# A change to a kernel

A Trainium2 kernel in raw Bass. Each change is traced through the code before it is run; then its result is given, and at the end why.

## The inputs

From the reference program:

~~~python
D_MODEL = 1024
BATCH = 1
SEQ = 512
DEPTH = 1
DEC_BATCH = 8
DEC_SEQ = 1
PAST_LEN = 2048
PAGE_SIZE = 128
HEAD_DIM = 64
D_MIX = D_MODEL
GROUP_W = D_MIX // 4
C_CONV = GROUP_W
H_NSA = GROUP_W // HEAD_DIM
H_MOBA = GROUP_W // HEAD_DIM
C_POOL = GROUP_W
CONV_W = 31
L_CMP = 32
CMP_STRIDE = 16
L_SEL = 64
N_SEL = 16
WINDOW = 512
MOBA_BLOCK = 256
MOBA_TOPK = 3
POOL_WINDOWS = (2, 4, 8, 16)
POOL_GROUPS = len(POOL_WINDOWS)
POOL_GW = C_POOL // POOL_GROUPS
POOL_MAX = max(POOL_WINDOWS)
D_FF = 4 * D_MODEL
ALPHA = (2 * DEPTH) ** 0.25
BETA = (8 * DEPTH) ** -0.25
LN_EPS = 1e-5
Q_CHUNK = 64
WIN_QBLOCK = 128
ATTN_SCALE = HEAD_DIM ** -0.5
N_CONV_IN = 2 * C_CONV
N_NSA_Q = H_NSA * HEAD_DIM
N_NSA_KV = 6 * HEAD_DIM
N_NSA_G = 3 * H_NSA
N_MOBA_IN = 3 * H_MOBA * HEAD_DIM
N_POOL_IN = C_POOL
N_IN = N_CONV_IN + N_NSA_Q + N_NSA_KV + N_NSA_G + N_MOBA_IN + N_POOL_IN
IN_SPLITS = tuple(int(s) for s in np.cumsum([N_CONV_IN, N_NSA_Q, N_NSA_KV, N_NSA_G, N_MOBA_IN]))
~~~

The reference program's inputs, by name, type and shape:

~~~text
x_prompt: float32 [1, 512, 1024]
x_sample: float32 [8, 1, 1024]
cache_moba_kv: float32 [1, 160, 128, 2, 4, 64]
cache_nsa_kv: float32 [1, 160, 128, 4, 64]
state_nsa_win: float32 [1, 8, 512, 2, 64]
state_conv: float32 [1, 8, 30, 256]
state_pool: float32 [1, 8, 15, 256]
page_table: int32 [8, 16]
w_in: float32 [1, 1024, 2188]
conv_dw: float32 [1, 31, 256]
conv_dw_b: float32 [1, 256]
conv_ln_g: float32 [1, 256]
conv_ln_b: float32 [1, 256]
conv_pw: float32 [1, 256, 256]
nsa_cmp_pos: float32 [1, 2, 32, 64]
nsa_cmp_w1: float32 [1, 2, 2048, 64]
nsa_cmp_w2: float32 [1, 2, 64, 64]
pool_w: float32 [1, 4, 64, 64]
pool_scale: float32 [1, 256]
w_out: float32 [1, 1024, 1024]
ln1_g: float32 [1, 1024]
ln1_b: float32 [1, 1024]
w_up: float32 [1, 1024, 4096]
w_down: float32 [1, 4096, 1024]
ln2_g: float32 [1, 1024]
ln2_b: float32 [1, 1024]
~~~

## The kernel

This version passes the check below. Parts that the changes do not touch are left out, as marked.

~~~python
import concourse.bass as bass
from concourse import mybir
from contextlib import ExitStack
import numpy as np
F32 = mybir.dt.float32
F32R = mybir.dt.float32r
BF16 = mybir.dt.bfloat16
I32 = mybir.dt.int32
ALU = mybir.AluOpType
ACT = mybir.ActivationFunctionType
AX = mybir.AxisListType
P = 128
D = 1024
KT = D // P
# ... lines 15 to 20 stand in the diff
NCHUNK = 128
NCMP = NCHUNK - 1
NCMP_P = T // 16 - 1
NSELB = 33
CW = 31
ALPHA = 2.0 ** 0.25
# ... lines 27 to 31 left out
S_CMP, S_Q, S_KSEL, S_KWIN, S_V, S_GATE, S_CA, S_CG, S_PO, S_MQ, S_MK, S_MV = 0, 1, 3, 4, 5, 6, 7, 9, 11, 13, 15, 17
NSLOT = 19
PANEL_SLOT = [S_CMP, S_CA, S_CA + 1, S_CG, S_CG + 1, S_Q, S_Q + 1, S_PO, S_PO + 1, S_MQ, S_MQ + 1,
              S_GATE, S_KSEL, S_V, S_MK, S_MK + 1, S_MV, S_MV + 1]
NSA_PANEL = PANEL_SLOT.index(S_Q + 1)
N_IN_PANELS = len(PANEL_SLOT)
GATE_PANEL = PANEL_SLOT.index(S_GATE)
NGATE = 12
# ... lines 40 to 42 left out
OUT0 = N_IN_PANELS
FFN = []
for _kind, _g in (("up", 0), ("up", 1), ("down", 0), ("up", 2), ("down", 1), ("up", 3), ("down", 2), ("down", 3)):
    FFN += [(_kind, _g, _n) for _n in range(KT)]
FF0 = OUT0 + KT
N_PANELS = FF0 + len(FFN)
# ... lines 49 to 53 left out
V_DW, V_DWB, V_CG, V_CB, V_PS, V_G1, V_B1, V_G2, V_B2, V_POS, V_W2, V_PW, V_PO = (
    0, 62, 64, 66, 68, 70, 78, 86, 94, 102, 134, 198, 710)
NVEC = 966
# ... lines 57 to 66 left out
    kind, t, j = COLS[n]
# ... lines 68 to 76 left out
def timeline():
    tl = [("load_x", 0), ("load_panel", 1), ("load_small", 0), ("load_panel", 2), ("load_w1", 0)]
    tl += [("split", 0)]
    tl += [("xsplit", k) for k in range(KT)]
    def panel(i, mid=()):
        out = []
        if i + 1 < N_PANELS and i + 1 != OUT0:
            out.append(("split", i + 1))
        if i + NRAW < N_PANELS and (i >= OUT0 or i + NRAW < OUT0):
            out.append(("load_panel", i + NRAW))
        out.append(("mm", i))
        out += list(mid)
        out.append(("evac", i))
        return out
# ... lines 91 to 105 left out
    M = lambda lo, hi: [s for u in range(lo, hi) for s in (("mu", u), ("mp", u - 1))]
# ... lines 107 to 109 left out
    for i in range(N_IN_PANELS):
# ... lines 111 to 144 left out
        if i == 14:
            tl += [("csc", 0), ("zcols", 0), ("win", 0), ("mu", 0)]
    tl += [("out_z", 0)]
# ... lines 148 to 152 left out
    for b in range(B + 1):
        side += [PAD] * PADS[4] + [("spv", b)] + ([("load_panel", OUT0 + b - 1)] if 1 <= b <= NRAW else [])
    side += [("split", OUT0), ("mpv", 0), ("fin", 0)]
    groups = [[("row", NR0 + n)] for n in range(NR - NR0)]
    groups[0].append(("lse", 0))
    for n in range(NC + 1):
        groups.append(([("cq", n)] if n < NC else []) + ([("lse", 1)] if n == 1 else [])
                      + ([("cv", n - 1)] if n else []) + ([("ao", out_of(n - 1))] if n and COL_LAST[n - 1] else []))
# ... lines 161 to 175 stand in the diff
        ACC.append(("mm", _s[1]))
    if _s[0] in ("pool", "cmean", "cvar"):
        ACC.append(_s)
    if _s[0] == "cpw":
# ... lines 180 to 193 stand in the diff
    return sum(reader(k) == r for k in ACC[:ACC_NO[key] + 1])
USES = [[], [], [], []]
for _s in [s for s in TL if s[0] in ("zrow", "vrow", "csc", "ctr", "cimp", "win", "mu", "mp", "stat", "back", "spv", "mpv", "fin", "lse")]:
    _k, _n = _s
    _banks = {"csc": (0,), "ctr": (1,), "cimp": (0, 1), "win": (0, 1), "back": (0, 1), "fin": (0, 1)}.get(_k, ())
# ... lines 199 to 216 left out
def build(nc, a, o):
    ctx = ExitStack()
    with ctx:
        def sem(name):
            return ctx.enter_context(nc.semaphore(name))
        at = [16512]
        def place(name, shape, dt=F32, offset=None):
            size = 4
            for s in shape[1:]:
                size *= s
            if offset is None:
                offset = at[0]
                at[0] += (size + 31) // 32 * 32
            return nc.alloc_sbuf_tensor_at(name, shape, dt, offset=offset)
        o_xres = at[0]
        xres = place("xres", [P, KT, NT])
        o_op = at[0]
        opH = place("opH", [P, KT, NT], F32R)
        opL = place("opL", [P, KT, NT], F32R)
# ... lines 236 to 239 left out
        o_z = at[0]
# ... lines 241 to 248 left out
        winV = place("winV", [P, B, 4, HD], F32, o_a + 8192)
        PT = place("PT", [P, 2, 2, T], F32, o_a + 16384)
        moba_hi = place("moba_hi", [P, 2, 4, 512], F32, o_a + 24576)
# ... lines 252 to 265 stand in the diff
        pa = place("pa", [P, T], F32, o_m + 10496)
        pb = place("pb", [P, NT], F32, o_m + 12544)
        sp = place("sp", [P, 2, B, 16], F32, o_m + 14624)
# ... lines 269 to 276 left out
        vec = place("vec", [P, NVEC])
# ... lines 278 to 290 left out
        bias = place("bias", [P, 1])
# ... lines 292 to 300 left out
        mean1024 = place("mean1024", [P, P])
# ... lines 302 to 304 left out
        epsc = onesc[:, 1:2]
# ... lines 306 to 332 left out
        psum = ctx.enter_context(nc.psum_tensor("psum", [P, 8, 512], F32))
        def acc(key):
            p = PAIR[ACC_NO[key]]
            return psum[:, 2 * p:2 * p + 2, :]
        def read(eng, key):
            eng.wait_ge(acc_read[reader(key)], nread(key))
        def bank_read(eng, k, step):
            eng.wait_ge(bfree[k], nth(k, step) + 1)
        raw_in = [sem(f"raw_in{i}") for i in range(NRAW)]
        xk_in = [sem(f"x_in{k}") for k in range(KT)]
        x_in, small_in, w1_in, ids_in = sem("x_in"), sem("small_in"), sem("w1_in"), sem("ids_in")
        nsa_in = [sem(f"nsa_in{i}") for i in range(2)]
        moba_in = [sem(f"moba_in{i}") for i in range(4)]
        win_in, selv_in, state_in = sem("win_in"), sem("selv_in"), sem("state_in")
        out_state, out_z, out_y, out_early, out_conv, out_rows = (
            sem("out_state"), sem("out_z"), sem("out_y"), sem("out_early"), sem("out_conv"), sem("out_rows"))
        xh_done, xl_done = sem("xh_done"), sem("xl_done")
        h_done, l_done, mm_done = sem("h_done"), sem("l_done"), sem("mm_done")
        acc_read = [sem("acc_read_by_scalar"), sem("acc_read_by_vector")]
        const_done = sem("const_done")
        vch, ach, pch, vtap, vln = sem("vector_chain"), sem("scalar_chain"), sem("gpsimd_chain"), sem("tap_done"), sem("ln_scaled")
        bias_in = sem("bias_in")
        xc_done, cmp_mm, cmp_t1, cmp_u, cmp_th, hid_done, kv_mm, kc_done = (
            sem("xc_done"), sem("cmp_mm"), sem("cmp_t1"), sem("cmp_u"), sem("cmp_th"), sem("hid_done"), sem("kv_mm"), sem("kc_done"))
# ... lines 357 to 387 stand in the diff
        def _(sp_):
            def load_panel(i):
                if i >= NRAW:
                    sp_.wait_ge(l_done, i - NRAW + 1)
                if OUT0 <= i < OUT0 + NRAW:
                    sp_.wait_ge(spv_mm, i - OUT0 + 1)
# ... lines 394 to 401 left out
            def load_unit(q):
                for p, v in enumerate(pages(q * 4, 4)):
                    sp_.dma_start(moba_ring[q % 4][:, p, :],
                                  a["moba_pages"][bass.ds(v, 1)].rearrange("a p n -> (a p) n")).then_inc(moba_in[q % 4], 16)
            for kind, n, *part in TL:
                if kind == "load_panel":
                    load_panel(n)
                elif kind == "load_x" and n == 0:
                    for k in range(KT):
                        sp_.dma_start(xres[:, k, :], a["xT"][:, k, :]).then_inc(xk_in[k], 16)
                        if k == 0:
                            load_panel(0)
                elif kind == "load_small":
                    sp_.dma_start(page_ids[:, :], a["page_table"]).then_inc(ids_in, 16)
                    sp_.dma_start(cst[:, :], a["consts"]).then_inc(small_in, 16)
                    sp_.dma_start(vec[:, :], a["vecs"]).then_inc(small_in, 16)
# ... lines 418 to 442 left out
                elif kind == "out_conv":
# ... lines 444 to 446 left out
                    sp_.wait_ge(pool_d, 1)
                    sp_.dma_start(o["pool_sample"], sp[:, :, :, :]).then_inc(out_conv, 16)
                elif kind == "load_lo":
                    sp_.wait_ge(conv_done, 1)
                    sp_.wait_ge(cpw_mm, 2)
                    sp_.wait_ge(pool_mm, 2)
# ... lines 453 to 455 left out
                elif kind == "out_z":
                    read(sp_, ("mm", N_IN_PANELS - 1))
                    sp_.dma_start(o["z_ksel"], zT[0:HD, S_KSEL, :]).then_inc(out_z, 16)
                    sp_.dma_start(o["z_kwin"], zT[0:HD, S_KWIN, :]).then_inc(out_z, 16)
                    sp_.dma_start(o["z_v"], zT[:, S_V, :]).then_inc(out_z, 16)
                    sp_.dma_start(o["z_moba"], zT[:, S_MK:S_MK + 4, :]).then_inc(out_z, 16)
# ... lines 462 to 465 left out
                elif kind == "mp" and n + 4 < MU:
                    sp_.wait_ge(mp_mm, n + 1)
                    load_unit(n + 4)
                elif kind == "selv" and n % 2 == 0:
                    if n == 0:
                        sp_.wait_ge(mm_done, N_IN_PANELS)
                    for p, v in enumerate(pages(4 * n, 4), 4 * n):
                        sp_.dma_start(selV[p // PAGES][:, p % PAGES, :],
                                      a["selv_pages"][bass.ds(v, 1)].rearrange("a p n -> (a p) n")).then_inc(selv_in, 16)
                elif kind == "stat" and n == 0:
                    sp_.wait_ge(mp_mm, MU - 3)
                    for p, v in enumerate(pages((B - 1) * PAGES, PAGES)):
                        sp_.dma_start(selV[B - 1][:, p, :],
                                      a["selv_pages"][bass.ds(v, 1)].rearrange("a p n -> (a p) n")).then_inc(selv_in, 16)
                elif kind == "load_x" and n == 1:
                    sp_.wait_ge(st_mm, B)
# ... lines 482 to 490 stand in the diff
            sp_.wait_ge(out_early, 32)
            sp_.wait_ge(out_conv, 48)
# ... lines 493 to 495 left out
        def _(pe):
            mm = nc.tensor.matmul
            def acc_wait(key):
                n = ACC_NO[key]
# ... lines 500 to 505 stand in the diff
            def panel(i, q=0, parts=1):
                key = ("mm", i)
                out = acc(key)
                if q == 0:
                    acc_wait(key)
                    pe.wait_ge(l_done, i + 1)
                M = P
                if i < N_IN_PANELS:
                    xh, xl = opH, opL
                    if i == GATE_PANEL:
                        M = NGATE
                elif i < FF0:
                    xh, xl = opH, opL
# ... lines 519 to 525 stand in the diff
                s = i % NW
                order = MIX_ORDER if OUT0 <= i < FF0 else range(KT)
                for t, k in list(enumerate(order))[q * KT // parts:(q + 1) * KT // parts]:
                    if i == OUT0:
                        pe.wait_ge(mixl, t + 1)
# ... lines 531 to 537 stand in the diff
                        a_h = wH[:, s].rearrange("p a b -> p (a b)")[:, k * NGATE:(k + 1) * NGATE]
# ... lines 539 to 545 stand in the diff
            def compress(rhs, n):
                for kv in range(2):
                    for r in range(8):
# ... lines 549 to 551 left out
            def cmp_kv(idx, n):
# ... lines 553 to 555 left out
                mm(psum[0:HD, 5, 0:n], vec[0:HD, V_W2:V_W2 + HD], hu[0:HD, 0, 0:n], start=True, stop=True)
                mm(psum[0:n, 5, 256:256 + HD], hu[HD:P, 0, 0:n], vec[HD:P, V_W2:V_W2 + HD], start=True, stop=True).then_inc(kv_mm, 1)
# ... lines 558 to 565 left out
            def row(n):
# ... lines 567 to 570 left out
                elif n == 0:
                    pe.wait_ge(gate_t, 1)
                    pe.wait_ge(vn_done, 1)
# ... lines 574 to 624 left out
            def pv(n):
# ... lines 626 to 633 left out
                for e in range(2):
# ... lines 635 to 637 left out
                    else:
                        src, off = {"sel": (0, 0), "win": (0, HD), "moba": (1 + t, base)}[kind]
# ... lines 640 to 649 left out
            for step in TL:
# ... lines 651 to 803 left out
                elif kind == "spv":
                    if n < B:
# ... lines 806 to 810 left out
                        nc.tensor.transpose(psum[:, 2, 0:P], Pwin[:, n, :], ident).then_inc(st_mm, 1)
# ... lines 812 to 828 left out
                    mm(out, wnew[:, 2, b, :], zs[:, 2, HD:P], start=False, stop=(b == B - 1), skip_group_check=True).then_inc(spv_mm, 1)
                elif kind == "mpv":
                    bank(1, step)
                    bank(2, step)
                    pe.wait_ge(md_done, 1)
# ... lines 834 to 844 left out
                    last.then_inc(mpv_mm, 1)
                elif kind == "fin":
                    bank(0, step)
                    bank(1, step)
                    pe.wait_ge(fin_o, 1)
                    bank_read(pe, 2, ("mpv", 0))
                    for k, src in ((0, On), (1, Om)):
# ... lines 852 to 876 stand in the diff
            steps = [0]
            def chain(ins):
                steps[0] += 1
                ins.then_inc(ach, 1)
                act.wait_ge(ach, steps[0])
            def zview(ap):
                return ap.rearrange("p (a b) -> p a b", a=2)
            up_no = 0
            for step in TL:
                kind, n, *part = step
                if kind == "xsplit":
                    act.wait_ge(xk_in[n], 16)
                    fn(opH[:, n, :], xres[:, n, :], ACT.Copy).then_inc(xh_done, 1)
                elif kind == "split":
                    act.wait_ge(raw_in[n % NRAW], 16 * (n // NRAW + 1))
                    if n >= NW:
                        act.wait_ge(mm_done, n - NW + 1)
                    if n in (OUT0, OUT0 + 1):
                        act.wait_ge(spv_mm, B - 1)
                    m = KT * (NGATE if n == GATE_PANEL else P)
                    fn(wH[:, n % NW].rearrange("p a b -> p (a b)")[:, 0:m], raw[:, n % NRAW, 0:m], ACT.Copy).then_inc(h_done, 1)
                elif kind == "evac" and n < N_IN_PANELS:
                    act.wait_ge(mm_done, n + 1)
                    slot, src = PANEL_SLOT[n], acc(("mm", n))[:, :, 0:HALF]
# ... lines 901 to 914 left out
                    last.then_inc(acc_read[0], 1)
# ... lines 916 to 1019 left out
                elif kind == "win":
                    bank_read(act, 0, step)
                    bank_read(act, 1, step)
                    fn(Pwin[:, :, :], Pwin[:, :, :], ACT.Exp).then_inc(win_exp, 1)
                elif kind == "mu":
                    u = n
                    if u < MU:
                        act.wait_ge(mmax, u + 1)
                        if u == 0:
                            act.wait_ge(out_early, 32)
                        if u >= 2:
                            act.wait_ge(mt_mm, u - 1)
                        fn(Pm[:, u % 2, :], psum[:, 0, 0:P], ACT.Exp, bias=nmM[:, u:u + 1],
                           accum_out=lM[:, u:u + 1]).then_inc(bfree[0], 1)
                elif kind == "comb" and n == 0:
                    act.wait_ge(comb_sub, 1)
                    fn(sm[:, 0:NGATE], zs[:, 0, 0:NGATE], ACT.Tanh, scale=0.5)
                    fn(eb[:, 2].rearrange("p h s -> p (h s)"), eb[:, 2].rearrange("p h s -> p (h s)"), ACT.Exp).then_inc(comb_exp, 1)
                elif kind == "back":
                    act.wait_ge(back_mm, 1)
                    fn(Wt[:, :, :], psum[:, 0, 0:13 * B].rearrange("p (s b) -> p s b", b=B), ACT.Copy).then_inc(bfree[0], 1)
                    fn(g0, psum[:, 1, 0:2], ACT.Copy).then_inc(bfree[1], 1)
                elif kind == "spv" and n < B:
                    act.wait_ge(st_mm, n + 1)
                    if n >= 2:
                        act.wait_ge(spv_mm, n - 1)
                    fn(PTw[:, n % 2, :, :], psum[:, 2, 0:P].rearrange("p (j h) -> p j h", j=4)[:, :, 0:H], ACT.Copy).then_inc(bfree[2], 1)
                elif kind == "fin":
                    act.wait_ge(fin_mm, 1)
                    for h in range(H):
                        base = HD * (h % 2)
                        last = fn(zT[base:base + HD, S_Q + h // 2, T:NT],
                                  psum[0:HD, 0, 0:256].rearrange("p (b x) -> p b x", x=32)[:, :, h], ACT.Copy)
                    last.then_inc(bfree[0], 1)
                elif kind == "msplit":
                    if n == 0:
                        act.wait_ge(mm_done, N_IN_PANELS)
                        read(act, ACC[NACC1 - 1])
                    if n == 4:
                        act.wait_ge(o_done, len(OUTS_OF))
                        bank_read(act, 0, ("fin", 0))
                        bank_read(act, 1, ("fin", 0))
                    k = MIX_ORDER[n]
# ... lines 1063 to 1093 stand in the diff
            def chain(ins):
                steps[0] += 1
                ins.then_inc(pch, 1)
                pool.wait_ge(pch, steps[0])
            for buf, value in ((mean1024[:, :], 1.0 / D), (mean256[:, :], 1.0 / 256), (onesc, 1.0), (epsc, EPS),
                               (QNa[:, :, :], 0.0), (QNb[:, :, :], 0.0), (QM[:, :, :, :], 0.0)):
                nc.gpsimd.memset(buf, value).then_inc(const_done, 1)
            up_no = 0
            for kind, n, *part in TL:
                if kind == "pdiff":
                    read(pool, ("mm", PANEL_SLOT.index(S_PO + 1)))
# ... lines 1105 to 1111 left out
                    else:
                        pool.wait_ge(pool_mm, 1)
                    def double(dst, src, w):
                        copy(dst[:, 0:w], src[:, 0:w])
                        chain(tt(dst[:, w:T], src[:, w:T], src[:, 0:T - w], ALU.add))
# ... lines 1117 to 1122 left out
                    for lo, s in ((0, pa), (HD, pb)):
                        q = slice(lo, lo + HD)
                        tt(pb[q, 0:16], s[q, 0:16], cst[q, C_INVC + 16 * n:C_INVC + 16 * n + 16], ALU.mult)
                        chain(nc.gpsimd.tensor_scalar(pb[q, 16:T], s[q, 16:T], cst[q, C_INVW + n:C_INVW + n + 1], None, ALU.mult))
                    for lo, w in ((0, w0), (HD, w1_)):
                        rows = slice(lo, lo + HD)
                        chain(copy(pb[rows, T:NT], sp[rows, n, :, 15]))
                        for k in range(1, w):
# ... lines 1131 to 1142 stand in the diff
                    up_no += 1
        @block.vector
        def _(dve):
            tt, ts, stt, red = nc.vector.tensor_tensor, nc.vector.tensor_scalar, nc.vector.scalar_tensor_tensor, nc.vector.tensor_reduce
            steps = [0]
            def chain(ins):
                steps[0] += 1
                ins.then_inc(vch, 1)
                dve.wait_ge(vch, steps[0])
            def zview(ap):
                return ap.rearrange("p (a b) -> p a b", a=2)
            def spread(ap, m):
                return ap.unsqueeze(len(ap.shape)).to_broadcast(list(ap.shape) + [m])
# ... lines 1156 to 1162 stand in the diff
                if kind == "xsplit":
                    dve.wait_ge(xh_done, n + 1)
                    tt(opL[:, n, :], xres[:, n, :], opH[:, n, :].bitcast(F32), ALU.subtract).then_inc(xl_done, 1)
                elif kind == "split":
                    dve.wait_ge(h_done, n + 1)
                    m = KT * (NGATE if n == GATE_PANEL else P)
                    tt(wL[:, n % NW].rearrange("p a b -> p (a b)")[:, 0:m], raw[:, n % NRAW, 0:m],
                       wH[:, n % NW].rearrange("p a b -> p (a b)")[:, 0:m].bitcast(F32), ALU.subtract).then_inc(l_done, 1)
                elif kind == "cmpp" or kind == "nsa":
                    idx = 0 if kind == "cmpp" else n + 1
                    m = NCMP if idx else NCMP_P
                    if idx == 0:
                        read(dve, ("mm", 0))
# ... lines 1176 to 1180 left out
                        nc.vector.tensor_copy(xc[:, :, :, 32:34], vec[:, V_POS:V_POS + 32].rearrange("p (k r h) -> p k r h", k=2, r=8)).then_inc(xc_done, 1)
# ... lines 1182 to 1188 left out
                    if kind == "nsa":
# ... lines 1190 to 1195 left out
                        tt(Psel[:, n, :].rearrange("p (s r) -> p s r", s=8), s, spread(nmS[:, n, :], HD), ALU.add).then_inc(ssel_sub, 1)
# ... lines 1197 to 1199 left out
                    stt(hu[:, 0, 0:m], hu[:, 1, 0:m], 1.0, hu[:, 2, 0:m], ALU.add, ALU.mult).then_inc(hid_done, 1)
# ... lines 1201 to 1437 left out
                elif kind == "back":
# ... lines 1439 to 1448 left out
                    last.then_inc(md_done, 1)
                elif kind == "spv" and n < B:
                    dve.wait_ge(st_mm, n + 1)
                    if n >= 2:
                        dve.wait_ge(spv_mm, n - 1)
# ... lines 1454 to 1460 left out
                elif kind == "mpv":
                    dve.wait_ge(spv_mm, B)
# ... lines 1463 to 1466 left out
                    last.then_inc(fin_o, 1)
                    dve.wait_ge(mpv_mm, 1)
                    tt(newV[:, :, :].rearrange("p c (h d) -> p c h d", h=H), psum[:, 1, :].rearrange("p (c h d) -> p c h d", c=2, h=H),
                       spread_at(spread(cst[:, C_HM:C_HM + H], HD), 1, 2), ALU.mult).then_inc(bfree[1], 1)
                    bank_read(dve, 1, step)
                    chain(red(Om[:, :, :], newV[:, :, :].rearrange("p c (h d) -> p c d h", h=H), AX.X, ALU.add))
                    tt(Om[:, :, :], Om[:, :, :], psum[:, 2, 0:P].rearrange("p (c d) -> p c d", c=2), ALU.add).then_inc(bfree[2], 1)
                elif kind == "fin":
                    dve.wait_ge(fin_mm, 1)
# ... lines 1476 to 1480 left out
                elif kind == "msplit":
                    dve.wait_ge(mixh, n + 1)
                    k = MIX_ORDER[n]
                    tt(opL[:, k, :], zT[:, MIX_SLOT[k], :], opH[:, k, :].bitcast(F32), ALU.subtract).then_inc(mixl, 1)
                elif kind == "evac" and OUT0 <= n < FF0:
                    dve.wait_ge(mm_done, n + 1)
                    dve.wait_ge(x_in, 16)
                    x = zview(xres[:, n - OUT0, :])
                    stt(x, x, ALPHA, acc(("mm", n))[:, :, 0:HALF], ALU.mult, ALU.add).then_inc(acc_read[1], 1)
# ... lines 1490 to 1527 stand in the diff
    w_in = x["w_in"][0]
    c0 = np.cumsum([0, 512, 256, 384, 12, 768, 256])
    kv, mo = c0[2], c0[4]
    r = lambda lo, n=P: list(range(lo, lo + n))
    cols = {S_CMP: r(kv), S_KSEL: r(kv + 128, 64) + r(kv + 256, 64), S_V: r(kv + 192, 64) + r(kv + 320, 64)}
    for t in range(2):
        cols[S_Q + t] = r(c0[1] + t * P)
        cols[S_CA + t] = r(c0[0] + t * P)
        cols[S_CG + t] = r(c0[0] + 256 + t * P)
        cols[S_PO + t] = r(c0[5] + t * P)
        for s, base in ((S_MQ, 0), (S_MK, 256), (S_MV, 512)):
            cols[s + t] = r(mo + base + t * P)
    def panel(w, rows, c):
        return w[rows][:, c].reshape(KT, P, len(c)).transpose(1, 0, 2)
# ... lines 1542 to 1544 left out
    for kind, g, n in FFN:
# ... lines 1546 to 1560 left out
    vec = np.zeros((P, NVEC), np.float32)
# ... lines 1562 to 1586 left out
    last = 16 * np.arange(NCMP_P) + 31
# ... lines 1588 to 1618 left out
def kernel(**inputs):
# ... lines 1620 to 1633 left out
    up = lambda v: np.ascontiguousarray(v)
# ... lines 1635 to 1643 left out
~~~

## The check

Each version is built for the chip and then run in the instruction-level simulator with its race detector on. The run must end, and the outputs must be finite and agree with the reference within bounds. A version can fail by a data race, a semaphore race, a deadlock, NaN or inf, wrong values, a read of memory that it has not written, or a refusal by the build. The simulator fills memory that was never written with NaN and refuses most reads of bytes that still belong to an earlier tile.

## Change 1, to the kernel above

~~~diff
--- before.py
+++ after.py
@@ -15,6 +15,7 @@
 T, B = 512, 8
 NT = T + B
 HALF = NT // 2
+NX = NT + 2
 H, HD = 4, 64
 PAGE, PAGES = 128, 16
 NPOOL = 160
@@ -161,15 +162,30 @@
     tl += spread(groups, side)
     tl += [("load_x", 1)]
     tl += [("msplit", q) for q in range(4, KT)]
+    def tail(n, m):
+        out = {1: [("xsum", n)]}.get(m, [])
+        out = out + [("pre", n, k) for k in {2: (3, 4), 3: (5,), 4: (6, 7)}.get(m, ())]
+        return out + [("xs", n, k) for k in {2: (0,), 3: (1, 2), 4: (3, 4), 5: (5,), 6: (6,), 7: (7,)}.get(m, ())]
     for i in range(OUT0, FF0):
-        tl += panel(i, [("mean", 0, i - OUT0 - 1)] if i > OUT0 else [])
-    tl += [("mean", 0, KT - 1), ("ln", 0)]
+        tl += panel(i, [("smean", 0)] if i == OUT0 + 2 else []) + tail(0, i - OUT0)
     for i in range(FF0, N_PANELS):
         k = i - (N_PANELS - KT)
-        tl += panel(i, [("mean", 1, k - 1)] if k > 0 else [])
-    tl += [("mean", 1, KT - 1), ("ln", 1)]
+        step = panel(i, [("smean", 1)] if k == 2 else [])
+        if i == FF0:
+            at_ = step.index(("evac", i))
+            step[at_:at_] = [("ln", 0), ("split", i + 2), ("lnv", 0)]
+        if i == FF0 + 1:
+            step.remove(("split", i + 1))
+        tl += step + (tail(1, k) if k >= 0 else [])
+        if i - FF0 < KT:
+            tl.append(("x1", i - FF0))
+        if 0 <= i - FF0 - 2 < KT:
+            tl.append(("x1a", i - FF0 - 2))
+    tl += [("ln", 1), ("lnv", 1), ("y", 0)]
     return tl
 TL = timeline()
+Y_POOL_SUB = (3, 4, 5, 6, 7)
+Y_ORDER = range(KT)
 ACC = []
 for _s in TL:
     if _s[0] == "mm" and (len(_s) == 2 or _s[2] == 0):
@@ -180,14 +196,13 @@
         ACC += [("cpw", 0), ("cpw", 1)]
 NACC1 = ACC.index(("mm", OUT0))
 NACC0 = ACC.index(("mm", 14))
-PAIR = [1 if NACC0 <= n < NACC1 else n % 2 for n in range(len(ACC))]
+NACCF = ACC.index(("mm", FF0))
+PAIR = [1 if NACC0 <= n < NACC1 else n % 2 if n < NACCF else (0, 1, 3)[(n - NACCF) % 3] for n in range(len(ACC))]
 ACC_NO = {k: n for n, k in enumerate(ACC)}
 def reader(key):
     kind, n = key
     if kind == "mm":
-        if OUT0 <= n < FF0 or (n >= FF0 and FFN[n - FF0][0] == "down"):
-            return 1
-        return 0
+        return int(n >= OUT0)
     return {"pool": 0, "cmean": 1, "cvar": 0, "cpw": 0}[kind]
 def nread(key):
     r = reader(key)
@@ -252,14 +267,23 @@
         moba_ring = [moba_lo[:, 0], moba_lo[:, 1], moba_hi[:, 0], moba_hi[:, 1]]
         selV = [place(f"selV{b}", [P, PAGES, HD], F32, o_raw + b * PAGES * HD * 4 if b < B - 1 else o_m) for b in range(B)]
         WB = place("WB", [B, 13, P], F32, o_op + 2 * NT * 4)
-        hidH = [place(f"hidH{g}", [P, KT, NT], F32R, o_z + g * 2 * KT * NT * 4) for g in range(2)]
-        hidL = [place(f"hidL{g}", [P, KT, NT], F32R, o_z + (2 * g + 1) * KT * NT * 4) for g in range(2)]
-        o_after_hid = o_z + 4 * KT * NT * 4
+        hidH = [place(f"hidH{g}", [P, KT, NT], F32R, (o_z, o_op)[g]) for g in range(2)]
+        hidL = [place(f"hidL{g}", [P, KT, NT], F32R, (o_z, o_op)[g] + KT * NT * 4) for g in range(2)]
+        oxH = place("oxH", [P, KT, NX], F32R, o_z + 2 * KT * NT * 4)
+        oxL = place("oxL", [P, KT, NX], F32R, o_z + 2 * KT * NT * 4 + KT * NX * 4)
+        o_after_hid = o_z + 2 * KT * NT * 4 + 2 * KT * NX * 4
         relu = place("relu", [P, 2, NT], F32, o_after_hid)
         hsq = place("hsq", [P, 2, NT], F32, o_after_hid + 2 * NT * 4)
         sqb = place("sqb", [P, 2, NT], F32, o_after_hid + 4 * NT * 4)
         std = place("std", [P, NT], F32, o_after_hid + 6 * NT * 4)
         lnt = place("lnt", [P, 4, NT], F32, o_after_hid + 7 * NT * 4)
+        xsum, qsum, dmul, dmean = (lnt[:, q, :] for q in range(4))
+        def centred(eng, n, k):
+            if k < 3:
+                eng.wait_ge(ln_d, 3 * n + k + 1)
+            else:
+                read(eng, ("mm", (OUT0, N_PANELS - KT)[n] + k))
+        wcol = place("wcol", [P, 3, 2], F32, o_after_hid + 11 * NT * 4)
         zc = place("zc", [P, 2, CW - 1 + T], F32, o_m)
         sc = place("sc", [P, 2, B, CW], F32, o_m + 4352)
         yc = place("yc", [P, 2, NT], F32, o_m + 6336)
@@ -357,31 +381,30 @@
         qn_done, qm_done = sem("qn_done"), sem("qm_done")
         ssel_mm, ssel_sub, ssel_exp = sem("ssel_mm"), sem("ssel_sub"), sem("ssel_exp")
         glu_done, conv_done = sem("glu_done"), sem("conv_done")
-        zr_mm, zr_done, zc_mm, vn_done, gate_t, gate_done = sem("zr_mm"), sem("zr_done"), sem("zc_mm"), sem("vn_done"), sem("gate_t"), sem("gate_done")
+        zr_mm, zc_mm, vn_done, gate_t, gate_done = (
+            sem("zr_mm"), sem("zc_mm"), sem("vn_done"), sem("gate_t"), sem("gate_done"))
         qk_done, max_done, exp_done, sum_done, ln_done, x_done, xt_mm, xth_done, cq_done, cexp_done, pv_done, o_done, pick_done = (
             sem("qk_done"), sem("max_done"), sem("exp_done"), sem("sum_done"), sem("log_done"), sem("shift_done"), sem("shift_t"),
             sem("shift_h"), sem("cq_done"), sem("cexp_done"), sem("pv_done"), sem("o_done"), sem("pick_done"))
-        pool_d, pool_mm, pool_done = sem("pool_d"), sem("pool_mm"), sem("pool_done")
-        cm_mm, cd_done, csq_done, cv_mm, cstd, cn_done, cth, cact, cpw_mm, cpw_done = (
-            sem("cm_mm"), sem("cd_done"), sem("csq_done"), sem("cv_mm"), sem("cstd"), sem("cn_done"), sem("cth"),
-            sem("cact"), sem("cpw_mm"), sem("cpw_done"))
+        pool_d, pool_mm = sem("pool_d"), sem("pool_mm")
+        cm_mm, csq_done, cv_mm, cn_done, cth, cact, cpw_mm = (
+            sem("cm_mm"), sem("csq_done"), sem("cv_mm"), sem("cn_done"), sem("cth"), sem("cact"), sem("cpw_mm"))
         bfree = [sem(f"bank_free{k}") for k in range(4)]
-        csc_mm, csc_sub, csc_exp, csc_done, ctr_mm, ctr_done, cimp_mm, sel_done = (
-            sem("csc_mm"), sem("csc_sub"), sem("csc_exp"), sem("csc_done"), sem("ctr_mm"), sem("ctr_done"),
-            sem("cimp_mm"), sem("sel_done"))
-        win_mm, win_sub, win_exp, win_l = sem("win_mm"), sem("win_sub"), sem("win_exp"), sem("win_l")
-        ms_mm, mmax, mexp, mt_mm, mpt, mp_mm, om_done = (
-            sem("ms_mm"), sem("mmax"), sem("mexp"), sem("mt_mm"), sem("mpt"), sem("mp_mm"), sem("om_done"))
-        stat_mm, stat_done, comb_sub, comb_exp, wb_done, back_mm, back_done = (
-            sem("stat_mm"), sem("stat_done"), sem("comb_sub"), sem("comb_exp"), sem("wb_done"), sem("back_mm"),
-            sem("back_done"))
-        pscaled, st_mm, spt, spt2, spv_mm, md_done, mpv_mm, fin_o, fin_mm, fin_done = (
-            sem("pscaled"), sem("st_mm"), sem("spt"), sem("spt2"), sem("spv_mm"), sem("md_done"), sem("mpv_mm"),
-            sem("fin_o"), sem("fin_mm"), sem("fin_done"))
+        csc_mm, csc_exp, csc_done, ctr_mm, ctr_done, cimp_mm = (
+            sem("csc_mm"), sem("csc_exp"), sem("csc_done"), sem("ctr_mm"), sem("ctr_done"), sem("cimp_mm"))
+        win_mm, win_exp, win_l = sem("win_mm"), sem("win_exp"), sem("win_l")
+        ms_mm, mmax, mt_mm, mp_mm, om_done = (
+            sem("ms_mm"), sem("mmax"), sem("mt_mm"), sem("mp_mm"), sem("om_done"))
+        stat_mm, comb_sub, comb_exp, wb_done, back_mm = (
+            sem("stat_mm"), sem("comb_sub"), sem("comb_exp"), sem("wb_done"), sem("back_mm"))
+        pscaled, st_mm, spv_mm, md_done, mpv_mm, fin_o, fin_mm = (
+            sem("pscaled"), sem("st_mm"), sem("spv_mm"), sem("md_done"), sem("mpv_mm"), sem("fin_o"), sem("fin_mm"))
         mixh, mixl = sem("mixh"), sem("mixl")
-        xr_done = sem("xr_done")
         ln_mm, ln_d, ln_sq, lnv_mm, ln_std, ln_n, ln_h, ln_l = (
             sem("ln_mm"), sem("ln_d"), sem("ln_sq"), sem("lnv_mm"), sem("ln_std"), sem("ln_n"), sem("ln_h"), sem("ln_l"))
+        xsum_done, smean_mm, dsum_done, qsum_done, ln_dm, ln_dsq, ln_var, ln_r, ln_c, ln_e, ln_m, up_t, wcol_done, ln_pre = (
+            sem("xsum_done"), sem("smean_mm"), sem("dsum_done"), sem("qsum_done"), sem("ln_dm"), sem("ln_dsq"), sem("ln_var"), sem("ln_r"),
+            sem("ln_c"), sem("ln_e"), sem("ln_m"), sem("up_t"), sem("wcol_done"), sem("ln_pre"))
         relu_done, sq_done, hidh_done, hid_l_done = sem("relu_done"), sem("sq_done"), sem("hidh_done"), sem("hid_l_done")
         block = ctx.enter_context(nc.Block())
         @block.sync
@@ -482,9 +505,9 @@
                     sp_.dma_start(xres[:, :, :], a["xT"]).then_inc(x_in, 16)
                 elif kind == "ln" and n == 0:
                     sp_.dma_start(o["win_sample"][:, 0:T - 1, :], a["state_win"][:, 1:T, :]).then_inc(out_state, 16)
-                elif kind == "ln" and n == 1:
-                    for k in range(KT):
-                        sp_.wait_ge(ln_n, KT + k + 1)
+                elif kind == "y":
+                    for k in Y_ORDER:
+                        sp_.wait_ge(ln_n, KT + Y_ORDER.index(k) + 1)
                         sp_.dma_start(o["y"][:, k, :], xres[:, k, :]).then_inc(out_y, 16)
             sp_.wait_ge(out_state, 16)
             sp_.wait_ge(out_z, 16 * 4)
@@ -500,6 +523,8 @@
                 last = [m for m in range(n) if PAIR[m] == PAIR[n]]
                 if last:
                     read(pe, ACC[last[-1]])
+                if n == NACCF + 2:
+                    pe.wait_ge(ln_var, 1)
                 if n >= NACC1 and n < NACC1 + 2:
                     for k in range(4):
                         pe.wait_ge(bfree[k], len(USES[k]))
@@ -519,7 +544,7 @@
                 else:
                     kind, g, n = FFN[i - FF0]
                     if kind == "up":
-                        xh, xl = opH, opL
+                        xh, xl = oxH, oxL
                     else:
                         xh, xl = hidH[g % 2], hidL[g % 2]
                         pe.wait_ge(hid_l_done, (g + 1) * KT)
@@ -531,7 +556,7 @@
                     if i == 0:
                         pe.wait_ge(xl_done, k + 1)
                     if i == FF0:
-                        pe.wait_ge(ln_l, k + 1)
+                        pe.wait_ge(ln_l, k + 2)
                     if M == P:
                         a_h, a_l = wH[:, s, k, :], wL[:, s, k, :]
                     else:
@@ -539,7 +564,8 @@
                         a_l = wL[:, s].rearrange("p a b -> p (a b)")[:, k * NGATE:(k + 1) * NGATE]
                     for j, (w, x) in enumerate(((a_h, xh), (a_h, xl), (a_l, xh))):
                         for hf in range(2):
-                            last = mm(out[0:M, hf, 0:HALF], w, x[:, k, hf * HALF:(hf + 1) * HALF],
+                            cols = NX - HALF if hf and x.shape[2] == NX else HALF
+                            last = mm(out[0:M, hf, 0:cols], w, x[:, k, hf * HALF:hf * HALF + cols],
                                       start=(t == 0 and j == 0), stop=(t == KT - 1 and j == 2))
                 if q == parts - 1:
                     last.then_inc(mm_done, 1)
@@ -852,25 +878,31 @@
                         for c in range(2):
                             last = nc.tensor.transpose(psum[0:HD, k, c * P:(c + 1) * P], src[:, c, :], ident)
                     last.then_inc(fin_mm, 1)
-                elif kind == "mean":
-                    k = part[0]
-                    m = ("mm", (OUT0 if n == 0 else N_PANELS - KT) + k)
-                    read(pe, m)
-                    if n == 0 and k == 0:
+                elif kind == "smean":
+                    if n == 0:
                         pe.wait_ge(cexp_done, NC)
                         pe.wait_ge(o_done, len(OUTS_OF))
+                    else:
+                        pe.wait_ge(ln_c, 1)
+                    pe.wait_ge(xsum_done, n + 1)
                     for hf in range(2):
-                        last = mm(psum[:, 4 + hf, 0:HALF], mean1024[:, :], xres[:, k, hf * HALF:(hf + 1) * HALF],
-                                  start=(k == 0), stop=(k == KT - 1))
-                    if k == KT - 1:
-                        last.then_inc(ln_mm, 1)
+                        last = mm(psum[:, 4 + hf, 0:HALF], mean1024[:, :], xsum[:, hf * HALF:(hf + 1) * HALF], start=True, stop=True)
+                    last.then_inc(smean_mm, 1)
                 elif kind == "ln":
-                    for k in range(KT):
-                        pe.wait_ge(ln_sq, n * KT + k + 1)
+                    if n == 1:
+                        read(pe, ACC[max(m for m in range(len(ACC)) if PAIR[m] == 3)])
+                    for bank0, buf, last_tile, done, sig in ((4, xsum, xres[:, KT - 1, :], dsum_done, ln_mm), (6, qsum, sqb[:, (KT - 1) % 2, :], qsum_done, lnv_mm)):
+                        pe.wait_ge(done, KT - 1 + n * (KT - 2))
                         for hf in range(2):
-                            last = mm(psum[:, 6 + hf, 0:HALF], mean1024[:, :], sqb[:, k % 2, hf * HALF:(hf + 1) * HALF],
-                                      start=(k == 0), stop=(k == KT - 1))
-                        last.then_inc(lnv_mm, 1)
+                            last = mm(psum[:, bank0 + hf, 0:HALF], mean1024[:, :], buf[:, hf * HALF:(hf + 1) * HALF], start=True, stop=(n == 0))
+                        if n == 1:
+                            if bank0 == 4:
+                                centred(pe, 1, KT - 1)
+                            else:
+                                pe.wait_ge(ln_sq, 2 * KT)
+                            for hf in range(2):
+                                last = mm(psum[:, bank0 + hf, 0:HALF], mean1024[:, :], last_tile[:, hf * HALF:(hf + 1) * HALF], start=False, stop=True)
+                        last.then_inc(sig, 1)
         @block.scalar
         def _(act):
             fn = nc.scalar.activation
@@ -1063,31 +1095,41 @@
                     fn(opH[:, k, :], zT[:, MIX_SLOT[k], :], ACT.Copy).then_inc(mixh, 1)
                 elif kind == "evac" and n >= FF0 and FFN[n - FF0][0] == "up":
                     g, m = FFN[n - FF0][1:]
-                    act.wait_ge(mm_done, n + 1)
-                    if up_no >= 2:
-                        act.wait_ge(hid_l_done, up_no - 1)
-                    chain_to = nread(("mm", n))
-                    fn(zview(relu[:, up_no % 2, :]), acc(("mm", n))[:, :, 0:HALF], ACT.Relu).then_inc(acc_read[0], 1)
-                    act.wait_ge(acc_read[0], chain_to)
+                    act.wait_ge(up_t, up_no + 1)
+                    fn(relu[:, up_no % 2, :], relu[:, up_no % 2, :], ACT.Relu, bias=wcol[:, up_no % 3, 0:1], scale=-1.0).then_inc(relu_done, 1)
+                    act.wait_ge(relu_done, up_no + 1)
                     if m == 0 and g >= 2:
                         act.wait_ge(mm_done, FF0 + FFN.index(("down", g - 2, KT - 1)) + 1)
                     fn(hidH[g % 2][:, m, :], relu[:, up_no % 2, :], ACT.Square).then_inc(hidh_done, 1)
                     up_no += 1
-                elif kind == "ln":
-                    for k in range(KT):
-                        act.wait_ge(ln_d, n * KT + k + 1)
-                        if k >= 2:
-                            act.wait_ge(lnv_mm, n * KT + k - 1)
-                        fn(sqb[:, k % 2, :], xres[:, k, :], ACT.Square).then_inc(ln_sq, 1)
-                    act.wait_ge(lnv_mm, (n + 1) * KT)
-                    fn(zview(std[:, :]), psum[:, 6:8, 0:HALF], ACT.Sqrt, bias=epsc).then_inc(ln_std, 1)
-                    for k in range(KT):
-                        act.wait_ge(vln, n * KT + k + 1)
-                        b = vec[:, (V_B1, V_B2)[n] + k:(V_B1, V_B2)[n] + k + 1]
-                        if n == 0:
-                            fn(opH[:, k, :], lnt[:, k % 4, :], ACT.Identity, bias=b).then_inc(ln_h, 1)
-                        else:
-                            fn(xres[:, k, :], lnt[:, k % 4, :], ACT.Identity, bias=b).then_inc(ln_n, 1)
+                elif kind == "xs":
+                    k = part[0]
+                    if k == 0 and n == 0:
+                        act.wait_ge(out_z, 16 * 4)
+                        act.wait_ge(smean_mm, 1)
+                        fn(oxH[:, :, NT], vec[:, V_B1:V_B1 + KT], ACT.Copy)
+                        fn(oxH[:, :, NT + 1], vec[:, V_G1:V_G1 + KT], ACT.Copy).then_inc(ln_h, 1)
+                    centred(act, n, k)
+                    if n == 0:
+                        fn(oxH[:, k, 0:NT], xres[:, k, :], ACT.Copy, scale=vec[:, V_G1 + k:V_G1 + k + 1]).then_inc(ln_h, 1)
+                    if k >= 2:
+                        act.wait_ge(qsum_done, n * (KT - 1) + max(k - 2, 1))
+                    fn(sqb[:, k % 2, :], xres[:, k, :], ACT.Square).then_inc(ln_sq, 1)
+                elif kind == "lnv":
+                    act.wait_ge(ln_mm, n + 1)
+                    fn(zview(dmul), psum[:, 4:6, 0:HALF], ACT.Square).then_inc(ln_dsq, 1)
+                    fn(zview(dmean), psum[:, 4:6, 0:HALF], ACT.Copy).then_inc(ln_c, 1)
+                    act.wait_ge(ln_var, n + 1)
+                    fn(std[:, :], std[:, :], ACT.Sqrt, bias=epsc).then_inc(ln_std, 1)
+                elif kind == "x1a":
+                    act.wait_ge(ln_m, n + 1)
+                    fn(xres[:, n, :], xres[:, n, :], ACT.Identity, bias=vec[:, V_B1 + n:V_B1 + n + 1],
+                       scale=vec[:, V_G1 + n:V_G1 + n + 1]).then_inc(ln_n, 1)
+                elif kind == "y":
+                    for q, k in enumerate(Y_ORDER):
+                        act.wait_ge(vln, 4 + q)
+                        fn(xres[:, k, :], xres[:, k, :], ACT.Identity, bias=vec[:, V_B2 + k:V_B2 + k + 1],
+                           scale=vec[:, V_G2 + k:V_G2 + k + 1]).then_inc(ln_n, 1)
         @block.gpsimd
         def _(pool):
             steps = [0]
@@ -1131,12 +1173,37 @@
                             chain(tt(pb[rows, T:NT], pb[rows, T:NT], sp[rows, n, :, 15 - k], ALU.add))
                     chain(nc.gpsimd.tensor_scalar(pb[:, T:NT], pb[:, T:NT], cst[:, C_INVW + n:C_INVW + n + 1], None, ALU.mult))
                     tt(pb[:, :], pb[:, :], x, ALU.subtract).then_inc(pool_d, 1)
-                if kind == "ln" and n == 0:
-                    for k in range(KT):
-                        pool.wait_ge(vln, k + 1)
-                        nc.gpsimd.tensor_scalar(xres[:, k, :], lnt[:, k % 4, :], vec[:, V_B1 + k:V_B1 + k + 1], None, ALU.add).then_inc(ln_n, 1)
+                if kind == "xsum":
+                    if n == 1:
+                        pool.wait_ge(ln_mm, 1)
+                    read(pool, ("mm", (OUT0, N_PANELS - KT)[n] + 1))
+                    nc.gpsimd.tensor_tensor(xsum, xres[:, 0, :], xres[:, 1, :], ALU.add).then_inc(xsum_done, 1)
+                elif kind == "xs" and 1 <= part[0] < KT - n:
+                    k = part[0]
+                    centred(pool, n, k)
+                    if k > 1:
+                        pool.wait_ge(dsum_done, n * (KT - 1) + k - 1)
+                    nc.gpsimd.tensor_tensor(xsum, xres[:, 0, :] if k == 1 else xsum, xres[:, k, :], ALU.add).then_inc(dsum_done, 1)
+                    pool.wait_ge(ln_sq, n * KT + k + 1)
+                    if k > 1:
+                        pool.wait_ge(qsum_done, n * (KT - 1) + k - 1)
+                    nc.gpsimd.tensor_tensor(qsum, sqb[:, 0, :] if k == 1 else qsum, sqb[:, k % 2, :], ALU.add).then_inc(qsum_done, 1)
+                elif kind == "x1":
+                    if n == 0:
+                        pool.wait_ge(ln_c, 1)
+                        pool.wait_ge(ln_r, 1)
+                        pool.wait_ge(ln_l, KT + 1)
+                        pool.wait_ge(ln_sq, KT)
+                    nc.gpsimd.tensor_tensor(xres[:, n, :], xres[:, n, :], dmean, ALU.subtract).then_inc(ln_e, 1)
+                    pool.wait_ge(ln_e, n + 1)
+                    nc.gpsimd.tensor_tensor(xres[:, n, :], xres[:, n, :], std[:, :], ALU.mult).then_inc(ln_m, 1)
+                elif kind == "y":
+                    pool.wait_ge(ln_c, 2)
+                    pool.wait_ge(ln_sq, 2 * KT)
+                    for q, k in enumerate(Y_POOL_SUB):
+                        nc.gpsimd.tensor_tensor(xres[:, k, :], xres[:, k, :], dmean, ALU.subtract).then_inc(ln_e, 1)
                 elif kind == "evac" and n >= FF0 and FFN[n - FF0][0] == "up":
-                    read(pool, ("mm", n))
+                    pool.wait_ge(relu_done, up_no + 1)
                     if up_no >= 2:
                         pool.wait_ge(hid_l_done, up_no - 1)
                     nc.gpsimd.tensor_tensor(hsq[:, up_no % 2, :], relu[:, up_no % 2, :], relu[:, up_no % 2, :], ALU.mult).then_inc(sq_done, 1)
@@ -1156,7 +1223,7 @@
             def spread_at(ap, axis, m):
                 shape = list(ap.shape)
                 return ap.unsqueeze(axis).to_broadcast(shape[:axis] + [m] + shape[axis:])
-            up_no = 0
+            up_no = hid_no = 0
             taps = 0
             for step in TL:
                 kind, n, *part = step
@@ -1490,38 +1557,78 @@
                 elif kind == "evac" and n >= FF0:
                     fkind, g, m = FFN[n - FF0]
                     if fkind == "up":
-                        dve.wait_ge(sq_done, up_no + 1)
-                        dve.wait_ge(hidh_done, up_no + 1)
-                        tt(hidL[g % 2][:, m, :], hsq[:, up_no % 2, :], hidH[g % 2][:, m, :].bitcast(F32), ALU.subtract).then_inc(hid_l_done, 1)
+                        src, buf = acc(("mm", n)), relu[:, up_no % 2, :]
+                        dve.wait_ge(mm_done, n + 1)
+                        if up_no == 0:
+                            dve.wait_ge(ln_r, 1)
+                        nc.vector.tensor_copy(wcol[:, up_no % 3, :], src[:, 1, HALF:HALF + 2]).then_inc(wcol_done, 1)
+                        tt(zview(buf), src[:, :, 0:HALF], zview(std[:, :]), ALU.mult).then_inc(acc_read[1], 1)
+                        read(dve, ("mm", n))
+                        dve.wait_ge(wcol_done, up_no + 1)
+                        stt(buf, dmul, wcol[:, up_no % 3, 1:2], buf, ALU.mult, ALU.subtract).then_inc(up_t, 1)
                         up_no += 1
-                    else:
+                    if hid_no < up_no - (fkind == "up"):
+                        dve.wait_ge(sq_done, hid_no + 1)
+                        dve.wait_ge(hidh_done, hid_no + 1)
+                        hg, hm_ = [(g_, m_) for k_, g_, m_ in FFN if k_ == "up"][hid_no]
+                        tt(hidL[hg % 2][:, hm_, :], hsq[:, hid_no % 2, :], hidH[hg % 2][:, hm_, :].bitcast(F32), ALU.subtract).then_inc(hid_l_done, 1)
+                        hid_no += 1
+                    if fkind == "down":
                         dve.wait_ge(mm_done, n + 1)
                         dve.wait_ge(acc_read[1], nread(("mm", n)) - 1)
                         if g == 0 and m == 0:
                             dve.wait_ge(ln_n, KT)
                         x = zview(xres[:, m, :])
                         stt(x, x, ALPHA if g == 0 else 1.0, acc(("mm", n))[:, :, 0:HALF], ALU.mult, ALU.add).then_inc(acc_read[1], 1)
-                elif kind == "ln":
-                    G = (V_G1, V_G2)[n]
-                    dve.wait_ge(ln_mm, n + 1)
-                    read(dve, ("mm", FF0 - 1 if n == 0 else N_PANELS - 1))
-                    for k in range(KT):
-                        tt(zview(xres[:, k, :]), zview(xres[:, k, :]), psum[:, 4:6, 0:HALF], ALU.subtract).then_inc(ln_d, 1)
+                elif kind == "pre":
+                    k = part[0]
+                    dve.wait_ge(smean_mm, n + 1)
+                    if n == 0:
+                        dve.wait_ge(x_in, 16)
+                    stt(zview(xres[:, k, :]), psum[:, 4:6, 0:HALF], -4.0 / ALPHA if n == 0 else -4.0, zview(xres[:, k, :]), ALU.mult, ALU.add).then_inc(ln_pre, 1)
+                    dve.wait_ge(ln_pre, n * 5 + k - 2)
+                elif kind == "xs":
+                    k = part[0]
+                    dve.wait_ge(smean_mm, n + 1)
+                    if k < 3:
+                        read(dve, ("mm", (OUT0, N_PANELS - KT)[n] + k))
+                        stt(zview(xres[:, k, :]), psum[:, 4:6, 0:HALF], -4.0, zview(xres[:, k, :]), ALU.mult, ALU.add).then_inc(ln_d, 1)
+                    if n == 0:
+                        if k == 0:
+                            dve.wait_ge(out_z, 16 * 4)
+                            dve.wait_ge(ln_h, 1)
+                            for q, at_ in enumerate((V_B1, V_G1)):
+                                last = tt(oxL[:, :, NT + q], vec[:, at_:at_ + KT], oxH[:, :, NT + q].bitcast(F32), ALU.subtract)
+                            last.then_inc(ln_l, 1)
+                        dve.wait_ge(ln_h, k + 2)
+                        centred(dve, n, k)
+                        stt(oxL[:, k, 0:NT], xres[:, k, :], vec[:, V_G1 + k:V_G1 + k + 1], oxH[:, k, 0:NT].bitcast(F32),
+                            ALU.mult, ALU.subtract).then_inc(ln_l, 1)
+                elif kind == "lnv":
+                    dve.wait_ge(lnv_mm, n + 1)
+                    dve.wait_ge(ln_dsq, n + 1)
+                    tt(zview(std[:, :]), psum[:, 6:8, 0:HALF], zview(dmul), ALU.subtract).then_inc(ln_var, 1)
+                    if n == 1:
+                        dve.wait_ge(ln_c, 2)
+                        dve.wait_ge(ln_sq, 2 * KT)
+                        for k in (0, 1, 2):
+                            tt(zview(xres[:, k, :]), zview(xres[:, k, :]), psum[:, 4:6, 0:HALF], ALU.subtract).then_inc(vln, 1)
                     dve.wait_ge(ln_std, n + 1)
-                    dve.wait_ge(ln_sq, (n + 1) * KT)
-                    dve.wait_ge(ln_d, (n + 1) * KT)
-                    chain(nc.vector.reciprocal(std[:, :], std[:, :]))
-                    for k in range(KT + 2):
-                        if k < KT:
-                            if k >= 4:
-                                dve.wait_ge(ln_n, n * KT + k - 3)
-                                if n == 0:
-                                    dve.wait_ge(ln_h, k - 3)
-                            stt(lnt[:, k % 4, :], xres[:, k, :], vec[:, G + k:G + k + 1], std[:, :], ALU.mult, ALU.mult).then_inc(vln, 1)
-                        if k >= 2 and n == 0:
-                            dve.wait_ge(ln_h, k - 1)
-                            dve.wait_ge(ln_n, k - 1)
-                            tt(opL[:, k - 2, :], xres[:, k - 2, :], opH[:, k - 2, :].bitcast(F32), ALU.subtract).then_inc(ln_l, 1)
+                    if n == 0:
+                        chain(nc.vector.reciprocal(std[:, :], std[:, :]))
+                        dve.wait_ge(ln_c, 1)
+                        tt(dmul, dmean, std[:, :], ALU.mult).then_inc(ln_r, 1)
+                        dve.wait_ge(ln_r, 1)
+                    else:
+                        nc.vector.reciprocal(std[:, :], std[:, :]).then_inc(ln_r, 1)
+                        dve.wait_ge(ln_r, 2)
+                elif kind == "y":
+                    for k in Y_ORDER:
+                        if k in Y_POOL_SUB:
+                            dve.wait_ge(ln_e, KT + Y_POOL_SUB.index(k) + 1)
+                        else:
+                            dve.wait_ge(vln, 3)
+                        tt(xres[:, k, :], xres[:, k, :], std[:, :], ALU.mult).then_inc(vln, 1)
 def layouts(x):
     f = lambda v: np.ascontiguousarray(v)
     xT = np.concatenate([x["x_prompt"].reshape(T, D), x["x_sample"].reshape(B, D)], 0).T
~~~

### Trace

1. The hunks in order.
 - `NX = NT + 2` = 522 columns.
 - Timeline: `tail` adds `xsum`, `pre`, `xs`; `smean` rides on the third panel; `ln`, `lnv` move inside panel FF0; `x1`, `x1a`, `y` are new.
 - `PAIR` rotates (0, 1, 3) from FF0; `reader` gives Vector every panel from OUT0.
 - SBUF: `hidH/hidL[1]` move to `o_op`; new `oxH`, `oxL`, `wcol`; `xsum, qsum, dmul, dmean` alias `lnt`.
 - Semaphores: unused ones dropped, fourteen added.
 - SP: y stores per tile. PE: 262-column second half, `smean`, new `ln`.
 - Scalar, GpSimd, Vector: new `xs`, `pre`, `lnv`, `x1`, `x1a`, `y`, and "up" evacuation.

2. The algebra. With r = 1/std, x = (c−d)·r·g + b, where c is the nearly centred tile and d its residual mean. Up output W·x = r·(W·(g·c)) − d·r·(W·g) + W·b. `oxH` columns NT and NT+1 hold B1 and G1, so `wcol[0]` = W·b and `wcol[1]` = W·g. Vector forms buf = acc·r, then `stt(buf, dmul, wcol1, buf, mult, subtract)` = d·r·Wg − acc·r. Relu with `scale=-1.0, bias=wcol0` gives acc·r − d·r·Wg + Wb. The signs close.

3. Does -4.0 match? `xsum` is the sum of tiles 0 and 1; `mean1024` scales by 1/1024, giving a quarter of the 256-feature mean: sum/1024, and times 4 is the two-tile mean. An estimate m suffices, as `ln` takes the residual. For `pre`, n=0: x' = x − 4s/ALPHA, then evac x'·ALPHA + acc = ALPHA·x − 4s + acc. Consistent. For n=1 the last down uses factor 1.0 and `pre` uses −4.0. Consistent.

4. Order of `pre` against evacuation. `tail(0, m)` follows panel m: m=2 pre 3,4; m=3 pre 5; m=4 pre 6,7. Tiles 3 to 7 are evacuated by Vector after those. `dve.wait_ge(ln_pre, n*5+k-2)`: k=3 gives 1, k=7 gives 5; n=1: 6..10. Good. `smean` for n=0 sits in panel OUT0+2's mid, before its evac; it needs `xsum_done` 1 from tail m=1. GpSimd's xsum waits on evac of OUT0+1. Good. For n=1, `pre` changes tile k after group-2 accumulation and before down g=3 tile k; the FFN end is down 2 then down 3, so `k = i-(N_PANELS-KT)` is down 3. Good.

5. Centred waits. `ln_d` increments in Vector for k<3: 3 per n, so 3n+k+1. k≥3 reads the evac. For xs order: m=2 →0, 3→1,2, 4→3,4, 5→5, 6→6, 7→7. The tile is always evacuated by then in Vector's own stream. `xs` k=0 is at m=2 with smean just before. Tile 2 is evacuated at m=2, pass at m=3. Good.

6. `xsum` lifetime. GpSimd's k=1 `xs` writes xsum = x0+x1, overwriting smean's input. It waits `centred(pool,n,1)` = ln_d 2, and Vector's ln_d follows its `smean_mm` wait, so PE has read it. Good. For k=1 the wait on tile 0 is implied by in-order Vector ln_d 2. `dsum_done`: n=0 gives 7 increments (k=1..7), n=1 gives 6 (k=1..6): total 13. PE waits `KT-1+n*(KT-2)` = 7, then 13. Pool's self-wait for n=1, k: 7+k−1. Good. qsum is the same.

7. `sqb` ring. Scalar waits at k≥2 for `qsum_done ≥ n*7+max(k-2,1)`. k=2 rewrites slot 0, read by qsum k=1 → 1. k=3 rewrites slot 1, also read by k=1 → 1. k=4 needs qsum k=2 → 2. k=7: 5. n=1, k=7 rewrites slot 1, needing qsum k=5 → 7+5=12. Good. For n=1, k=0,1, slots 0 and 1 were last read by qsum k=6,7 of n=0; is that waited for? Scalar passes `ln_var` 1 in `lnv`, which follows `lnv_mm`, which follows qsum_done 7. Good. Qsum k=1 for n=1 writes qsum after `ln_sq` 10, hence after PE read of it. xsum for n=1 waits `ln_mm` 1. Good.

8. `ln_sq` waits by Pool: n*8+k+1; Scalar increments 8 each n. PE's n=1 uses `last_tile` sqb slot 1 with ln_sq 16. Good. `start=False` follows start=True in the same bank: accumulates.

9. Banks. smean uses 4,5 = pair 2, which PAIR from FF0 never names; pair 3 (6,7) is used by `ln` variance and by FF0+2 onward. `n == NACCF+2` waits `ln_var` 1, the Vector read of banks 6,7. Ln n=0 variance: banks 6,7 earlier? During attention phase those are guarded by `o_done` and `cexp_done` at smean, as before. For n=1, `read(pe, ACC[max… PAIR==3])`: last pair-3 accumulator. Good. Pair index n−NACCF counts 64 FFN panels; previous use read by `last`. FF0 uses pair 0, last used by an OUT panel by parity; FF0+1 uses pair 1. Good.

10. Banks 4,5 conflict: Scalar's `lnv` reads 4:6 twice (dmul, dmean). Vector's n=1 subtract reads 4:6 after `ln_c` 2: ordered. For n=0 Vector reads only 6:8 after `ln_dsq`. Does smean n=1 overwrite 4,5 after Scalar reads? `ln_c` 1. Does PE `ln` overwrite 4,5 while Vector reads them in `pre`/`xs`? Vector's readers are pre and xs k<3; PE waits dsum_done 7, which needs tile 7's evac in Vector order. For n=1 dsum_done 13 needs tile 6's evac, later than pre (m≤4) and xs 2. Good.

11. `dmul`, `dmean`, `std` lifetimes. n=1: Scalar's dmul Square overwrites dmul read by Vector `stt` of "up" panels; all ups precede last downs, and ln_mm 2 needs Vector evac past them. dmean n=1 overwritten while Pool's `x1` reads it: x1 7 done → ln_m → x1a → `ln_n` 8, waited by Vector at down g=0,m=0. Good. std n=1 `tt` write is after those reads as well; Scalar sqrt in place waits ln_var. Reciprocal waits ln_std.

12. std n=0: Vector tt → ln_var → Scalar Sqrt → ln_std → reciprocal chain → dmul `ln_r`, whose write overwrites dmul read by Vector's own tt (earlier, ln_var seen via Scalar). Pool waits ln_r 1 after chain: std visible. dmean written under ln_c. Good.

13. Deadlock at FF0. Panel FF0's list: split FF0+1, load_panel, mm FF0, then ln, split FF0+2, lnv, evac. Split FF0+2 on Scalar waits `mm_done ≥ n-NW+1`. NW is on unprinted lines; the original splits were one ahead, and with NW=2 this asks for mm FF0 done, which PE issues before `ln`. Mm FF0 needs only ln_l and pair-0 read. `raw_in` for FF0+2: load_panel FF0+2 must be issued earlier; with NRAW ≥2 it is at or before panel FF0. No cycle. Panel FF0+1 then drops `split FF0+2`; Vector and Scalar share the order.

14. FF0 waits `ln_l k+2`: Vector's increments 1 for the columns, then k: total 9. x1 waits ln_l 9. Good. Scalar's ln_h: 1 plus k+1, Vector waits k+2. Scalar's xs k=0 `centred` waits ln_d 1, which Vector raises before waiting ln_h 1: no cycle. First `fn(oxH[:,:,NT])` has no increment, but the second's completion on a strict FIFO carries it.

15. Does `oxH` overlay live bytes? The old hid tiles of g=1 sat at o_z+2·KT·NT·4, so ox exceeds that region by 128 bytes in total, and the relu block shifts by 128. zT and the tail around `o_z` are read by out_z DMAs (waited), by `msplit` (Vector and Scalar, all before) and by `o_m` residents. `xs` at OUT0+2 is earlier than the old hid writes, and lnt's xsum is written at OUT0+1. Whoever used `o_after_hid` bytes earlier: conv and attention tiles at `o_m`, `o_a`, finished by the `o_done` and `bank_read` waits at msplit n=4.  The first writer moves from `ln` to the `xsum` step, which reads the evacuation of OUT0+1; that evacuation follows PE's `mixl` waits and hence those waits in `msplit`. The exact ends of the unprinted buffers are not shown, so the residual 152 bytes of growth cannot be totalled.

16. `hidH[1]` over opH/opL: Scalar writes it after `mm_done` of FF0+8, when every OUT panel's matmul is complete. Closed.

17. The delayed hidL. At the evac of up u, Vector finishes hid u−1; the first down after a group finishes the last one before waiting `mm_done`. Group 0's 8 are complete by up 8; down 0's wait of 8 holds. Hid 15 is done at down 0 m=0, down 1 needs 16; hid 31 at down 2 m=0, down 3 needs 32. No cycle. `relu[u%2]` rewritten at u: Vector already waited `sq_done` and `hidh_done` u−1, covering u−2. `wcol[u%3]` is covered too. hsq keeps its `hid_l_done` u−1 wait.

18. x1/x1a/down 0. x1a 7 is placed after FF0+9, before down 0 at FF0+16, which waits `ln_n` 8. x1 writes xres after ln_l 9 and ln_sq 8; each same-engine pair carries `ln_e`. Closed.

19. y. Vector's three subtractions raise vln to 3, then each product adds one, and Scalar waits 4+q. Pool's `ln_e` runs 9 to 13, matching `KT+index+1`. Tile 7's PE read precedes ln_mm 2, ln_c 2. SP waits ln_n 9..16.

20. Operands: matmul half 262×4 = 1048 bytes fits a 2 KiB bank; GpSimd touches only SBUF, as the Trainium skill's PSUM page requires; each Vector op takes one PSUM tensor; 262 is even.

21. Forecast: no failure found. The riskiest access is `ln`'s variance matmul and FF0+2 sharing banks 6 and 7, closed by `if n == NACCF + 2: pe.wait_ge(ln_var, 1)`. The remaining doubt is the earlier writes over unprinted regions of step 15.

Verdict before the run: it passes the check (chance of passing: 76 in 100).

### Result

The version passed the check. It also gave the right result on a Trainium2 chip.

## Why change 1 passed

A near version failed with a data race:

~~~text
PsumBankConflict: PSUM bank conflict (core 0): DVE READ(psum) and the earlier Activation READ(psum) both use PSUM bank 4, partitions 0-31, and nothing orders them: the earlier instruction is Activation instruction #509 and engine DVE is only synchronized with Activation instructions through #508.
Prior Instruction I-10572 : ACT Activation out=[dt.float32@lnt_82_set+1560:[[2080, 128], [1, 520]]] in=[dt.float32@psum_set+2048:[[4096, 128], [512, 2], [1, 260]], 0, 1, 0] func=ActivationFunctionType.Copy  update:S[ln_c]++1
[cut]
~~~

From that version to this one (the hunks that bear on the fault; 6 others are left out):

~~~diff
--- before.py
+++ after.py
@@ -1621,5 +1610,5 @@
                     tt(zview(std[:, :]), psum[:, 6:8, 0:HALF], zview(dmul), ALU.subtract).then_inc(ln_var, 1)
                     if n == 1:
-                        dve.wait_ge(ln_mm, 2)
+                        dve.wait_ge(ln_c, 2)
                         dve.wait_ge(ln_sq, 2 * KT)
                         for k in (0, 1, 2):
~~~

The place that could most easily have broken is PSUM bank 4 in the last `lnv`. Scalar reads banks 4 and 5 twice: the Square into `dmul` raises `ln_dsq`, then the Copy into `dmean` raises `ln_c`. Vector then subtracts `psum[:, 4:6, 0:HALF]` from tiles 0 to 2.

In this version `dve.wait_ge(ln_c, 2)` stands before those subtractions, so both Scalar reads are over. The near version had `dve.wait_ge(ln_mm, 2)` there, which only shows that PE has written the mean. Its `dve.wait_ge(ln_dsq, n + 1)` covers the Square.

The message fits: the prior access is an Activation Copy from `psum_set+2048`, updating `ln_c`, numbered #509, and Vector is synchronized only through #508, likely the Square. The DVE reader is not named by id; it is likely the first subtraction.

The deciding rule is the message's: two engines using one bank and the same partitions need an order, even for two reads. The Trainium skill's PSUM page agrees, counting reads against reads as a collision.

Elsewhere the new banks hold: `if n == NACCF + 2: pe.wait_ge(ln_var, 1)` keeps FF0+2's matmuls off banks 6 and 7 until Vector has read the variance. The near version on a chip: not run.

The trace in hindsight. The forecast was right. Step 10 decided it: "Vector's n=1 subtract reads 4:6 after `ln_c` 2: ordered" is the line the near version lacked.

Step 13 is false in "Mm FF0 needs only `ln_l` and pair-0 read": `panel` also runs `pe.wait_ge(l_done, i + 1)`. That is met by the FF0 split in the preceding panel, so no cycle follows.

Step 21 put the main risk on banks 6 and 7; the near run broke on bank 4.

Step 13 rested on an unprinted NW and NRAW, step 15 on unprinted buffer ends, and step 14 on the order of completion behind a strict FIFO. The pass shows no fault there in the simulator, and the chip run gave the right result.

To carry over. When an engine's PSUM read follows another engine's reads of the same bank after the same matmul, check that its wait covers the last of those reads; a wait on the matmul that filled the bank or on an earlier read does not.
